# A change to a kernel

A Trainium2 kernel in raw Bass. Each change is traced through the code before it is run; then its result is given, and at the end why.

## The inputs

From the reference program:

~~~python
D_MODEL = 1024
BATCH = 1
SEQ = 256
DEPTH = 1
DEC_BATCH = 8
DEC_SEQ = 8
PAST_LEN = 2048
PAGE_SIZE = 128
D_MIX = D_MODEL
H_A = 4
DK_A = D_MIX // 2 // H_A
DV_A = D_MIX // 2 // H_A
H_B = 4
DV_B = D_MIX // 2 // H_B
DK_B = DV_B // 2
CONV_W = 4
CONV_CH = H_A * (2 * DK_A + DV_A)
CHUNK = 64
N_EXPERTS = 32
TOP_K = 4
D_FF = D_MODEL
SWIGLU_LIMIT = 7.0
SWIGLU_ALPHA = 1.702
MOE_BLOCK = 128
PLE_DIM = 256
EPS = 1e-6
NEG = -1e30
SPLITS = (CONV_CH, H_A * DV_A, H_A, H_A,
          H_B * DK_B, H_B * DK_B, H_B * DV_B, H_B * DV_B, H_B, H_B)
IN_W = sum(SPLITS)
kernel_name = "hymba_gdn_mlstm_moe_ple_step"
~~~

## The kernel

This version passes the check below. Parts that the changes do not touch are left out, as marked.

~~~python
from contextlib import ExitStack
import concourse.bass as bass
from concourse import mybir
F32 = mybir.dt.float32
I32 = mybir.dt.int32
F32R = mybir.dt.float32r
ALU = mybir.AluOpType
ACT = mybir.ActivationFunctionType
AX = mybir.AxisListType.X
P = 128
D = 1024
KD = D // P
FF = 1024
H = 4
DK = 128
# ... lines 16 to 18 left out
NSEQ = 8
LS = 8
TP = 256
NTOK = TP + NSEQ * LS
# ... lines 23 to 40 left out
XCS = CW - 1 + LS
XC = XCW + NSEQ * XCS
# ... lines 43 to 48 left out
def build(nc, a, o):
    with ExitStack() as ctx:
        sems = {}
        def sb(name, shape, dt=F32):
            return ctx.enter_context(nc.sbuf_tensor(name, shape, dt))
        def sem(name):
            if name not in sems:
                sems[name] = ctx.enter_context(nc.semaphore(name))
            return sems[name]
# ... lines 58 to 60 left out
        xT = sb("xT", [P, KD, NTOK])
        Sf = sb("Sf", [P, NSEQ * H * DK])
        S = Sf[:, :].rearrange("p (s h v) -> p s h v", s=NSEQ, h=H)
        Cs = sb("Cs", [P, NSEQ, 2, DK + 1])
        SC = sb("SC", [P, 15, H * P])
        ident = sb("ident", [P, P])
        ones = sb("ones", [P, P])
        upto = sb("upto", [P, P])
        upto_s = sb("upto_s", [64, 64])
        before = sb("before", [P, P])
        seg_s = sb("seg_s", [64, 64])
        negU = sb("negU", [P, P])
        negU_s = sb("negU_s", [64, 64])
        negL = sb("negL", [P, P])
        negL_s = sb("negL_s", [64, 64])
        lastr = sb("lastr", [P, P])
        lastr_s = sb("lastr_s", [64, 64])
        inds = sb("inds", [64, NSEQ])
        inds4 = sb("inds4", [64, 4])
        lasts = sb("lasts", [64, NSEQ])
        iota_i = sb("iota_i", [P, SL], I32)
        iota_s = sb("iota_s", [P, SL])
        prow = sb("prow", [77, P])
        pcol = sb("pcol", [P, 77])
        bc16 = sb("bc16", [P, 16])
        rbias = sb("rbias", [P, NE])
        g16 = sb("g16", [P, 3, 16])
        z8 = sb("z8", [P, 3, 8])
        t8 = sb("t8", [P, 3, 8])
        gl8 = sb("gl8", [P, 3, 8])
        coef = sb("coef", [P, 8])
        beta = sb("beta", [P, 3, H])
        igc = sb("igc", [P, 3, H])
        gcb = sb("gcb", [P, 3, 8])
        gto = sb("gto", [P, 3, 8])
        ex = sb("ex", [P, 3, 12])
        kco = sb("kco", [P, 3, H])
        glx = sb("glx", [64, NSEQ, 8])
        egx = sb("egx", [P, NSEQ, 8])
        ms = sb("ms", [P, 3, 12, H])
        st = sb("st", [P, 3, 2, H])
        fx = sb("fx", [64, NSEQ, H])
        ftp = sb("ftp", [P, NSEQ, 2])
# ... lines 104 to 109 stand in the diff
        w16 = sb("w16", [P, KD, 32])
        stack = sb("stack", [P, 32])
        rw = sb("rw", [P, KD, NE])
        lg = sb("lg", [P, 3, NE])
        posb = sb("posb", [P, 3, NB])
        gateb = sb("gateb", [P, 3, NB])
        etabf = sb("etabf", [P, NB])
        etab = sb("etab", [P, NB], I32)
        ntotf = sb("ntotf", [P, 1])
        ntot = sb("ntot", [P, 1], I32)
        MPREV, MCUM, MT, MNEW, DEN, RDEN, EINT, EMT, WL, FT = range(10)
        PB = [ctx.enter_context(nc.psum_tensor(f"bank{i}", [P, 512], F32)) for i in range(8)]
        at = 0
        def take(n):
            nonlocal at
            at += n
            return ring[:, at - n:at]
        qkv = take(NCH * NTOK).rearrange("p (c t) -> p c t", c=NCH)
        assert at <= 2 * SLOTW
        at = 2 * SLOTW
        qm = take(H * NTOK).rearrange("p (h t) -> p h t", h=H)
        kp = take(2 * NTOK).rearrange("p (q t) -> p q t", q=2)
        Sp = take(H * DK).rearrange("p (h v) -> p h v", h=H)
        Cp = take(2 * (DK + 1)).rearrange("p (q v) -> p q v", q=2)
        va = [take(H * (DK + 1)).rearrange("p (h v) -> p h v", h=H) for t in range(2)]
        assert at <= 4 * SLOTW
        at = 4 * SLOTW
        xcf = take(NCH * XC)
        xc = xcf.rearrange("p (c t) -> p c t", c=NCH)
        szo = take(8 * NTOK).rearrange("p (c t) -> p c t", c=8)
        lvl = take(7 * P).rearrange("p (l x) -> p l x", l=7)
        va.append(take(H * (DK + 1)).rearrange("p (h v) -> p h v", h=H))
        assert at <= NGU * SLOTW
        wbuf = [ring[:, (8 + 2 * i) * SLOTW:(10 + 2 * i) * SLOTW].rearrange("p (k n) -> p k n", k=KD) for i in range(2)]
        wo = ring[:, 8 * SLOTW:12 * SLOTW].rearrange("p (k n) -> p k n", k=KD)
        wple = ring[:, 8 * SLOTW:12 * SLOTW].rearrange("p (k n) -> p k n", k=KD)
        fgain = ring[:, 4 * SLOTW:4 * SLOTW + D]
        srow = ring[:, 10 * SLOTW:11 * SLOTW]
        xs = XS[:, :, :].rearrange("p t d -> p (t d)")
        vexp = [xs[0:64, 512 * i:512 * i + 512].rearrange("p (s v) -> p s v", s=4) for i in range(H)]
        crow = xcf[0:27, 0:NCH * P]
        scf = SC[:, :, :].rearrange("p b x -> p (b x)")
# ... lines 152 to 168 left out
        def strip_rows(g):
            return strips[:, g:g + H, 24:280].rearrange("p h (s c) -> p h s c", c=32)[:, :, :, 0:LS]
        def strip(g, i):
            return strips[:, g, 24 + 32 * i - LS * (i % 4):56 + 32 * i - LS * (i % 4)]
# ... lines 173 to 197 left out
        gT = etake(NTOK)
# ... lines 199 to 207 left out
        lgp = scf[:, 2048:2048 + NTOK]
        ptk = scf[:, 3072:3072 + 3 * PLE].rearrange("p (t d) -> p t d", t=3)
        pT = scf[:, 3840:3840 + 2 * NTOK].rearrange("p (k t) -> p k t", k=2)
# ... lines 211 to 251 left out
        def _(sp):
# ... lines 253 to 260 left out
            for g, (_, c0) in enumerate(GROUPS):
# ... lines 262 to 270 left out
                if g == 1:
# ... lines 272 to 274 left out
                    for s in range(NSEQ):
                        sp.dma_start(ms[LS * s:LS * s + LS, 2, MPREV, :], a["state_mlstm_m"][0, s:s + 1, :].to_broadcast([LS, H]))\
                            .then_inc(sem("S_in"), 16)
                    sp.dma_start(Cs[:, :, :, 0:DK].rearrange("p s q v -> p (s q) v"),
                                 a["state_mlstm_c"].rearrange("o s (q h) k v -> (h k) (o s q) v", h=2)).then_inc(sem("C_in"), 16)
                    sp.dma_start(Cs[:, :, :, DK:DK + 1].rearrange("p s q v -> p (s q) v"),
                                 a["state_mlstm_n"].rearrange("o s (q h) (k u) -> (h k) (o s q) u", h=2, u=1),
                                 allow_slow_non_contiguous=True).then_inc(sem("C_in"), 16)
                    sp.dma_start(gmoe[:, :, :].rearrange("p h (j i) -> p h j i", i=2),
                                 a["norm_moe_g"].rearrange("o (h j p i) -> p (o h) j i", h=2, j=2, i=2)).then_inc(sem("rw_in"), 16)
                    sp.dma_start(rbias[:, :], a["router_b"].to_broadcast([P, NE])).then_inc(sem("rw_in"), 16)
                    sp.dma_start(rw[:, :, :], a["router_w"].rearrange("o (k p) n -> p (o k) n", p=P)).then_inc(sem("rw_in"), 16)
            sp.wait_ge(sem("proj"), sum(x < 6 for x, _ in PROD))
            sp.dma_start(wo[:, 4:8, :], w_out[:, 4:8, :]).then_inc(sem("wo_in"), 16)
            sp.wait_ge(sem("proj"), len(PROD))
            sp.dma_start(wo[:, 0:4, :], w_out[:, 0:4, :]).then_inc(sem("wo_in"), 16)
            sp.wait_ge(sem("wqS_ps"), 1)
            sp.wait_ge(sem("strips"), 2)
            load_pair(sp, 0, 0)
            sp.wait_ge(sem("Sp_done"), 2)
            sp.dma_start(o["gdn_p"][0, 0].rearrange("h k v -> k h v"), Sp).then_inc(sem("p_stored"), 16)
            sp.wait_ge(sem("Cp_done"), 2)
            sp.dma_start(o["c_p"].rearrange("o b (q h) k v -> (h k) (o b q) v", h=2), Cp[:, :, 0:DK]).then_inc(sem("p_stored"), 16)
            sp.dma_start(o["n_p"].rearrange("o b (q h) (k u) -> (h k) (o b q) u", h=2, u=1), Cp[:, :, DK:DK + 1],
                         allow_slow_non_contiguous=True).then_inc(sem("p_stored"), 16)
            sp.wait_ge(sem("mnew"), 2)
            sp.dma_start(o["m_p"][0], ms[0:1, 1, MNEW, :]).then_inc(sem("out"), 16)
            sp.wait_ge(sem("p_stored"), 48)
            sp.wait_ge(sem("kb_ps"), 3)
            load_pair(sp, 0, 2)
            sp.wait_ge(sem("wqS_ps"), 2)
            load_pair(sp, 0, 4)
            sp.wait_ge(sem("mix"), 6)
            for t in range(3):
                sp.dma_start(ptk[0:ROWS[t], t, :], tok_dram(p_in, t)).then_inc(sem("p_in"), 16)
            sp.dma_start(plw, a["ple_w"].rearrange("o (k p) n -> p (o k) n", p=P)).then_inc(sem("p_in"), 16)
            sp.wait_ge(sem("Ss_done"), H)
            sp.dma_start(o["gdn_s"].rearrange("o s h k v -> k (o s h) v"), S.rearrange("p s h v -> p (s h) v"))\
                .then_inc(sem("S_stored"), 16)
            sp.wait_ge(sem("vx"), H + 2)
            load_pair(sp, 0, 6)
            sp.wait_ge(sem("x1_ps"), 5)
            for c in range(NGU, NCK, 2):
# ... lines 318 to 335 stand in the diff
            with sp.Fori(0, rest) as i:
                b = i + 1
                e = sp.value_load(etab[0:1, bass.ds(b + 1, 1)], min_val=0, max_val=NE - 1)
                for c in range(0, NGU, 2):
                    sp.wait_ge(sem("w_used"), used(b, c + 1))
                    load_pair(sp, e, c)
                e = sp.value_load(etab[0:1, bass.ds(b, 1)], min_val=0, max_val=NE - 1)
                for c in range(NGU, NCK, 2):
                    sp.wait_ge(sem("w_used"), used(b, c + 1))
                    load_pair(sp, e, c)
            e = sp.value_load(etab[0:1, bass.ds(last_b, 1)], min_val=0, max_val=NE - 1)
            for i in range(0, NDN, 2):
                sp.wait_ge(sem("w_used"), used(last_b, i + 1))
                sp.dma_start(ring[:, i * SLOTW:(i + 2) * SLOTW], w_dn[e, :, i // 2, :]).then_inc(sem(f"w_full{i}"), 16)
            w_ple = a["ple_gate_w"].rearrange("o (k p) n -> p (o k) n", p=P)
            for i in range(NDN):
                sp.wait_ge(sem("w_used"), used(last_b, NGU + i))
                sp.dma_start(wple[:, 2 * i:2 * i + 2, :], w_ple[:, 2 * i:2 * i + 2, :]).then_inc(sem("ple_in"), 16)
            sp.dma_start(fgain, a["final_norm_g"].rearrange("(o d) -> o d", o=1).to_broadcast([P, D])).then_inc(sem("fgain_in"), 16)
            sp.wait_ge(sem("y_ready"), 1)
            sp.dma_start(y_out[1], X[0:64, 2, :]).then_inc(sem("out"), 16)
            sp.wait_ge(sem("y_ready"), 2)
            sp.dma_start(y_out[0][0:P, :], X[:, 0, :]).then_inc(sem("out"), 16)
            for m in range(2):
                sp.wait_ge(sem("y_ready"), 3 + m)
# ... lines 361 to 367 stand in the diff
            def link(ins):
                n[0] += 1
                ins.then_inc(sem("pool_chain"), 1)
                pool.wait_ge(sem("pool_chain"), n[0])
            def keep(ap, pattern, base, cm, fill, op=ALU.is_ge):
                link(nc.gpsimd.affine_select(out=ap, in_=ap, compare_op=op, fill=fill, base=base, pattern=pattern,
                                             channel_multiplier=cm))
            def fill(ap, v):
                link(nc.gpsimd.memset(ap, v))
            fill(ident[:], 0.0)
            keep(ident[:], [[-1, P]], 0, 1, 1.0, ALU.not_equal)
            nc.gpsimd.memset(ones[:], 1.0).then_inc(sem("consts"), 1)
            fill(epsc[:, 0:1], EPS)
            fill(epsc[:, 1:2], float(DK) * EPS)
            fill(mhalf[:], -0.5)
            fill(xc[:, :, 0:CW - 1], 0.0)
            for t in range(3):
                fill(va[t][:, :, DK:DK + 1], 1.0)
            fill(qm, 0.0)
            fill(g16[:], 0.0)
            fill(w16[:, :, 16:32], 0.0)
            fill(gcb[:], 0.0)
            fill(gto[:], 0.0)
            fill(nst[:], 1.0)
            fill(lg[:], 0.0)
            fill(XS[64:128, 2, :], 0.0)
            nc.gpsimd.memset(ms[:], 0.0).then_inc(sem("consts"), 1)
            def rsqrt(ready, count, done, out, in_):
                pool.wait_ge(sem(ready), count)
                sh = list(in_.shape)
                e = mhalf[0:sh[0], :] if len(sh) == 2 else None
                nc.gpsimd.tensor_tensor(out, in_, e.to_broadcast(sh), ALU.pow).then_inc(sem(done), 1)
            for t in range(3):
                rsqrt("ms0", t + 1, "rs0", nst[0:ROWS[t], 2, t:t + 1], nst[0:ROWS[t], 1, t:t + 1])
            def segments(ap, cols=False):
                v = ap if cols else ap.rearrange("p (s i) -> p s i", s=NSEQ)
                z = [] if cols else [[0, LS]]
                keep(v, [[-LS, NSEQ]] + z, 0, 1, 0.0)
                keep(v, [[LS, NSEQ]] + z, LS - 1, -1, 0.0)
            fill(upto[:], 1.0)
            keep(upto[:], [[1, P]], 0, -1, 0.0)
            fill(seg_s[:], 1.0)
# ... lines 410 to 426 left out
            keep(lasts[:], [[-LS, NSEQ]], -(LS - 1), 1, 1.0, ALU.not_equal)
            fill(lastr_s[:], 0.0)
            keep(lastr_s[:].rearrange("p (s i) -> p s i", s=NSEQ), [[-LS, NSEQ], [0, LS]], -(LS - 1), 1, 1.0, ALU.not_equal)
# ... lines 430 to 440 left out
            for i, c in enumerate(order):
# ... lines 442 to 444 left out
                nc.gpsimd.tensor_tensor(SC[:, 4 + i % 2, 0:NTOK], qkv[:, c, :], qkv[:, c, :], ALU.mult).then_inc(sem("sq"), 1)
# ... lines 446 to 451 left out
            for t in range(3):
                for i in range(2):
                    R = ROWS[t]
                    rsqrt("hms", 2 * t + i + 1, "hrs", ms[0:R, t, 10 + i, :], st[0:R, t, i, :])
# ... lines 456 to 458 left out
            for t in range(3):
                R = ROWS[t]
                rsqrt("ms", 1 + t, "rs", nst[0:R, 2, t:t + 1], nst[0:R, 1, t:t + 1])
            for i in range(6):
                t = [2, 0, 1, 2, 0, 1][i]
                rsqrt("ms", 4 + i, "rs", nst[0:ROWS[t], 2, t:t + 1], nst[0:ROWS[t], 1, t:t + 1])
        @block.tensor
        def _(pe):
            mm = nc.tensor.matmul
            turn = nc.tensor.transpose
# ... lines 469 to 472 left out
            for c in range(NCH):
                turn(PB[1][:, 24 * c:24 * c + 24], srow[0:24, c * P:c * P + P], ident[0:24, 0:24])
            for c in range(16):
                last = turn(PB[2][:, NE * c:NE * c + NE], srow[32:64, spread(c, 4)], ident[32:64, 32:64])
            last.then_inc(sem("rows_used"), 1)
            pe.wait_ge(sem("params_in"), 16 * 6)
            turn(PB[0][:, 0:77], prow[:, :], ident[0:77, 0:77]).then_inc(sem("pcolT"), 1)
            def turn_x():
                for t in range(3):
                    R = ROWS[t]
                    pe.wait_ge(sem("xs"), t + 1)
                    for hb in range(2):
# ... lines 485 to 487 left out
                        for k in range(4):
                            c = 4 * hb + k
                            last = turn(PB[4 + i % 2][:, k * P:k * P + R], XS[0:R, t, c * P:c * P + P], ident[0:R, 0:R])
                        last.then_inc(sem("xsT"), 1)
            def turn_rows_x(t, banks):
                R = ROWS[t]
                for hb in range(2):
                    for k in range(4):
                        c = 4 * hb + k
                        last = turn(PB[banks[hb]][:, k * P:k * P + R], X[0:R, t, c * P:c * P + P], ident[0:R, 0:R])
# ... lines 498 to 503 left out
            for i in range(2):
                for g in range(4):
                    last = mm(PB[0][32 * g:32 * g + 32, 0:NTOK], w16[:, 4 * i + g, :], xT[:, 4 * i + g, :], start=(i == 0), stop=(i == 1),
                              skip_group_check=True)
            last.then_inc(sem("g16_ps"), 1)
            def project(j, k):
# ... lines 510 to 520 left out
                else:
                    ins = mm(out[:, 0:NTOK], w[:, k, c * P:c * P + P], xT[:, k, :], start=(k == 0), stop=(k == KD - 1))
# ... lines 523 to 530 left out
            def norm_pair(p):
                if p == 0:
                    pe.wait_ge(sem("rows_out"), 2)
                for i in (2 * p, 2 * p + 1):
# ... lines 535 to 537 left out
                    mm(PB[1 + i % 2][:, 0:NTOK], ones[:], SC[:, 4 + i % 2, 0:NTOK], start=True, stop=True).then_inc(sem("nrm"), 1)
# ... lines 539 to 564 left out
            for c in range(NCH):
                turn(bank(3 + c // 4, 27, c % 4, P), SC[:, 14, 27 * c:27 * c + 27], ident[:]).then_inc(sem("cnewT"), 1)
            fill(KD)
            def prepare(t):
# ... lines 569 to 578 left out
                for h in range(H):
                    last = turn(bank(3, R, h, P), qkv[:, 4 + h, tk], ident[:])
                last.then_inc(sem("kqv_ps"), 1)
                for h in range(H):
                    last = turn(bank(4, R, h, P), qkv[:, 8 + h, tk], ident[:])
                last.then_inc(sem("kqv_ps"), 1)
            def turn_decay(t):
                R = ROWS[t]
                pe.wait_ge(sem("P1"), t + 1)
                for h in range(H):
                    last = turn(bank(5, R, h, R), B_P1[t][0:R, h, 0:R], ident[0:R, 0:R])
                last.then_inc(sem("A_ps"), 1)
            def invert_y(t, l, b):
                R = ROWS[t]
                for h in range(H):
                    last = mm(bank(b, R, h, R), B_A[t][0:R, h, 0:R], ident[0:R, 0:R] if l == 0 else B_W[t][0:R, h, 0:R],
                              start=True, stop=True)
                last.then_inc(sem("Y_ps"), 1)
            def invert_tw(t, l, b):
                R = ROWS[t]
                Tl = [ident[0:R, 0:R] if l == 0 else B_T[t][0:R, h, 0:R] for h in range(H)]
# ... lines 600 to 605 left out
            def sample_step(n):
# ... lines 607 to 616 left out
                elif n == 2:
                    for h in range(H):
                        turn(out(0, h), B_P1[2][0:64, h, :], ident[0:64, 0:64])
                    for h in range(H):
                        last = mm(out(1, h), qkv[:, 4 + h, tk], qkv[:, h, tk], start=True, stop=True)
                elif n in (3, 4):
                    for h in range(H):
                        last = turn(bank(7, 64, h, P), qkv[:, (4 if n == 3 else 8) + h, tk], ident[:])
                else:
                    l, second = divmod(n - 5, 2)
                    for h in range(H):
                        Tl = ident[0:64, 0:64] if l == 0 else B_T[2][0:64, h, :]
                        if not second:
                            last = mm(out(0, h), B_A[2][0:64, h, :], ident[0:64, 0:64] if l == 0 else B_W[2][0:64, h, :],
# ... lines 631 to 643 left out
            pe.wait_ge(sem("A"), 1)
# ... lines 645 to 647 left out
            pe.wait_ge(sem("A"), 2)
# ... lines 649 to 704 left out
            def gdn_state_sample():
                pe.wait_ge(sem("wT"), 2)
                pe.wait_ge(sem("S_in"), 16 + 16 * NSEQ)
# ... lines 708 to 737 left out
            def gdn_turn(t):
                R = ROWS[t]
                pe.wait_ge(sem("on"), t + 1)
                for h in range(H):
                    last = turn(bank(1 if t < 2 else 3, P, h, R), B_ON[t][0:R, h, :], ident[0:R, 0:R])
                last.then_inc(sem("mixT_ps"), 1)
            def m_scores(t):
# ... lines 745 to 750 left out
                for q in range(2):
                    last = turn(bank(6, R, q, P), kp[:, q, tk], ident[:])
                last.then_inc(sem("kb_ps"), 1)
            def m_old_state_sample():
# ... lines 755 to 757 left out
                for q in range(2):
                    for j in range(4):
                        for hh in range(2):
                            for g in range(2):
                                i = 4 * g + j
                                last = mm(PB[1][64 * hh + 32 * g:64 * hh + 32 * g + 32, 129 * q:129 * q + 129],
                                          strip(2 * H + 2 * q + hh, i), Cs[:, i, q, :], start=(j == 0), stop=(j == 3),
                                          skip_group_check=True)
                last.then_inc(sem("qC_ps"), 1)
            def m_last_max(t):
                pe.wait_ge(sem("mt"), t + 1)
                mm(PB[7][0:ROWS[t], 0:H], lastr[:] if t < 2 else lastr_s[:], ms[0:ROWS[t], t, MT, :], start=True, stop=True)\
                    .then_inc(sem("mnew_ps"), 1)
            def m_turn_scores(t):
                R = ROWS[t]
                pe.wait_ge(sem("s"), t + 1)
                for h in range(H):
                    last = turn(bank(5, R, h, R), M_S[0:R, h, 0:R], ident[0:R, 0:R])
                last.then_inc(sem("sT_ps"), 1)
            def m_num(t):
                R = ROWS[t]
                pe.wait_ge(sem("sT"), t + 1)
                pe.wait_ge(sem("mnew"), t + 1)
# ... lines 781 to 798 left out
            def m_forget_sample():
                pe.wait_ge(sem("fx"), 1)
                mm(PB[6][:, 0:NSEQ * H], ones[0:64, :], fx[:].rearrange("p s h -> p (s h)"), start=True, stop=True)\
                    .then_inc(sem("ft_ps"), 1)
            def m_update_sample(q):
# ... lines 804 to 809 left out
                if q == 0:
                    for i in range(4):
                        last = mm(PB[3][:, NTOK + NSEQ * (i // 2):NTOK + NSEQ * (i // 2) + NSEQ], M_KW[0:64, i, :], inds[:, :],
                                  start=(i % 2 == 0), stop=(i % 2 == 1), skip_group_check=True)
                last.then_inc(sem("dC_ps"), 1)
            def m_turn(t):
                R = ROWS[t]
                pe.wait_ge(sem("hn"), t + 1)
                for h in range(H):
                    last = turn(bank(7, P, h, R), M_ON[t][0:R, h, :], ident[0:R, 0:R])
# ... lines 820 to 878 left out
            for t in range(3):
                R = ROWS[t]
                for k in range(2):
                    last = turn(PB[3 + 3 * k][:, OFF[t]:OFF[t] + R], ptk[0:R, t, P * k:P * k + P], ident[0:R, 0:R])
            last.then_inc(sem("turned"), 1)
            gdn_state_update(2)
            pe.wait_ge(sem("x1"), 4)
            pe.wait_ge(sem("taken"), TAKEN["pT"])
# ... lines 887 to 903 left out
            router_part(6, 256, NTOK)
# ... lines 905 to 921 left out
            pe.wait_ge(sem("Cs_done"), 2)
# ... lines 923 to 931 left out
                .then_inc(sem("turned"), 1)
# ... lines 933 to 941 left out
            def turn_rows(b):
                pe.wait_ge(sem("xrow"), b + 1)
                for j in range(4):
                    last = turn(PB[7][:, P * j:P * j + P], xrow[:, spread(j, 2)], ident[:, :])
                last.then_inc(sem("xg_ps"), 1)
            def turn_select(b, bank):
                pe.wait_ge(sem("selg"), b + 1)
                for t in range(3):
                    last = turn(PB[bank][:, P * t:P * t + P], SELG[:, t, :, :].rearrange("p h s -> p (h s)"), ident[:, :])
# ... lines 951 to 957 left out
                    for d in range(2 if t == 2 else 1):
                        for h in range(2):
                            r = (h + d) % 2
                            out = PB[Y_BANKS[t][h]]
                            if t < 2:
                                last = mm(out[:, :], SELT[SL * h:SL * h + SL, P * t:P * t + P], yS[SL * h:SL * h + SL, :],
                                          start=True, stop=True)
                            else:
                                last = mm(out[64 * r:64 * r + 64, 0:256], SELT[SL * h:SL * h + SL, 256:320],
                                          yS[SL * h:SL * h + SL, 256 * r:256 * r + 256], start=True, stop=True, skip_group_check=True)
                    last.then_inc(sem("x2_ps"), 1)
            def up_chunk(b, c):
                if c % 2 == 0:
                    pe.wait_ge(sem(f"w_full{c}"), 16 * b + 16)
                w = slot(c)
                for j in range(2):
                    for h in range(2):
                        last = mm(PB[j][SL * h:SL * h + SL, :], xg[:, c % 4, c // 4, :], w[:, FF * h + 512 * j:FF * h + 512 * j + 512],
                                  start=(c == 0), stop=(c == NGU - 1), skip_group_check=True)
                last.then_inc(sem("w_used"), 1)
            def down_chunk(b, c, at):
                if c % 2 == 0:
                    pe.wait_ge(sem(f"w_full{at}"), 16 * b + (16 if at == c else 32))
                w = slot(at)
                for kk in range(2):
                    for h in range(2):
                        last = mm(PB[4][SL * h:SL * h + SL, :], act_t[:, 2 * (c - NGU) + kk, :], w[:, D * kk + 512 * h:D * kk + 512 * h + 512],
                                  start=(c == NGU and kk == 0), stop=(c == NCK - 1 and kk == 1), skip_group_check=True)
                last.then_inc(sem("w_used"), 1)
            def turn_hidden(b):
                pe.wait_ge(sem("hS"), b + 1)
                if not (type(b) is int and b == 0):
                    pe.wait_ge(sem("up"), b)
                for m in range(KD):
                    last = turn(PB[2 + m // 4][:, P * (m % 4):P * (m % 4) + P], hS[:, spread(m, 4)], ident[:, :])
                last.then_inc(sem("hT_ps"), 1)
            def down(b):
                pe.wait_ge(sem("act"), b + 1)
                for c in range(NGU, NCK):
                    down_chunk(b, c, c)
            def expert(b, age):
                pe.wait_ge(sem("xg"), b + 1)
                for c in range(NGU):
                    up_chunk(b, c)
                    if age == 0 and c == 2:
# ... lines 1003 to 1008 stand in the diff
                        gather(b + 1, age)
                if age >= 2:
                    pe.wait_ge(sem("x2"), 6 * (b - 2) + 7)
                if age >= 1:
                    down(b - 1)
                turn_rows(b + 1)
                if age >= 1:
                    turn_select(b - 1, 5)
                turn_hidden(b)
            pe.wait_ge(sem("XN"), 3)
            pe.wait_ge(sem("pw"), 1)
            ple_part_sample()
            gather(0)
            turn_rows(0)
            pe.wait_ge(sem("pw"), 6)
            pe.wait_ge(sem("Cs_done"), 3)
            expert(0, 0)
            expert(1, 1)
            rest = pe.value_load(ntot[0:1, 0:1], min_val=NE - 2, max_val=NB - 3)
            with pe.Fori(0, rest) as i:
                expert(i + 2, 2)
            last_b = rest + 1
            SUMB = [(5, 6), (7, 3), (0, 1)]
            def sum_slots(t, start, stop):
                for h in range(2):
                    last = mm(PB[SUMB[t][h]][0:ROWS[t], :], SELT[SL * h:SL * h + SL, OFF[t]:OFF[t] + ROWS[t]],
                              yS[SL * h:SL * h + SL, :], start=start, stop=stop, skip_group_check=True)
                return last
            def sum_bias(t):
                for n in range(2):
                    mm(PB[SUMB[t][n]][0:ROWS[t], :], gT[0:NE, OFF[t]:OFF[t] + ROWS[t]], bdr[:, 512 * n:512 * n + 512],
                       start=False, stop=False, skip_group_check=True)
            pe.wait_ge(sem("selT"), rest + 1)
            pe.wait_ge(sem("yS"), rest + 1)
            pe.wait_ge(sem("x2"), 6 * rest + 1)
            pe.wait_ge(sem("taken"), TAKEN["gT"])
            pe.wait_ge(sem("bdr_in"), 16)
            for t in (0, 2):
                sum_slots(t, True, False)
                sum_bias(t)
            pe.wait_ge(sem("xg"), last_b + 2)
            pe.wait_ge(sem("up"), last_b + 1)
# ... lines 1051 to 1088 left out
        def _(act):
# ... lines 1090 to 1111 left out
            A(pcol[:, :], PB[0][:, 0:77], ACT.Copy).then_inc(sem("pcol"), 1)
            act.wait_ge(sem("rows_used"), 1)
            for w in range(CW - 1):
                last = A(xc[:, :, XCW + w::XCS], PB[1][:, 0:24 * NCH].rearrange("p (c s w) -> p c s w", c=NCH, w=CW - 1)[:, :, :, w],
                         ACT.Copy)
            last.then_inc(sem("rows_out"), 1)
            A(bgu[:].rearrange("p c e -> p (c e)"), PB[2][:, :], ACT.Copy).then_inc(sem("rows_out"), 1)
# ... lines 1119 to 1127 left out
            def proj_out(j):
# ... lines 1129 to 1132 left out
                if name in ("k", "q", "v"):
                    ch = {"q": 0, "k": 4, "v": 8}[name] + c
                    A(xc[:, ch, CW - 1:XCW], src[:, 0:TP], ACT.Copy)
                    last = A(xc[:, ch, XCW:XC].rearrange("p (s x) -> p s x", s=NSEQ)[:, :, CW - 1:XCS],
                             src[:, TP:NTOK].rearrange("p (s x) -> p s x", s=NSEQ), ACT.Copy)
                elif name == "qkb" and c < 2:
                    A(qm[0:64, 2 * c, :], src[0:64, 0:NTOK], ACT.Copy, scale=DQ ** -0.5)
                    last = A(qm[64:128, 2 * c + 1, :], src[64:128, 0:NTOK], ACT.Copy, scale=DQ ** -0.5)
                elif name == "qkb":
                    last = A(kp[:, c - 2, :], src[:, 0:NTOK], ACT.Copy)
                elif name == "vb":
                    R = ROWS[c]
                    last = A(va[c][0:R, :, 0:DK], src[0:R, :].rearrange("p (h v) -> p h v", h=H), ACT.Copy)
                elif name == "z":
                    act.wait_ge(sem("proj"), j + 1)
                    last = A(szo[:, c, :], src[:, 0:NTOK], ACT.Silu)
                else:
                    last = A(szo[:, 4 + c, :], src[:, 0:NTOK], ACT.Sigmoid)
# ... lines 1151 to 1156 left out
            def silu(i):
# ... lines 1158 to 1161 left out
                A(qkv[:, ch, TP:NTOK].rearrange("p (s x) -> p s x", s=NSEQ),
                  src[:, XCW:XC].rearrange("p (s x) -> p s x", s=NSEQ)[:, :, 0:LS], ACT.Silu).then_inc(sem("silu"), 1)
            def roots(p):
                for i in (2 * p, 2 * p + 1):
# ... lines 1166 to 1169 left out
                    A(SC[:, 2 + i % 2, 0:NTOK], PB[1 + i % 2][:, 0:NTOK], ACT.Sqrt, bias=epsc[:, 1:2] if q else epsc[:, 0:1],
                      scale=float(DK) if q else 1.0).then_inc(sem("nrm_out"), 1)
# ... lines 1172 to 1175 left out
            for j in range(LATE):
                if j == 18:
                    act.wait_ge(sem("rows_stored"), 32)
                if 18 <= j <= 21:
                    ins = A(strips[:, 3 * (j - 18):3 * (j - 17), :].rearrange("p g c -> p (g c)"), ones[:, 0:1].to_broadcast([P, 3 * 280]),
                            ACT.Copy, scale=0.0)
                    if j == 21:
                        ins.then_inc(sem("strips"), 1)
                if j == 22:
                    act.wait_ge(sem("strips"), 1)
                    A(strip_rows(0), qkv[:, 0:H, 256:320].rearrange("p h (s i) -> p h s i", i=LS), ACT.Copy)
                    A(strip_rows(2 * H), qm[:, :, 256:320].rearrange("p h (s i) -> p h s i", i=LS), ACT.Copy).then_inc(sem("strips"), 1)
# ... lines 1188 to 1203 left out
                if j == 13:
                    act.wait_ge(sem("silu"), NCH)
                    act.wait_ge(sem("conv"), NCH)
                    for c in range(3):
                        act.wait_ge(sem("cnewT"), 4 * c + 4)
                        A(crow[0:27, 512 * c:512 * c + 512], PB[3 + c][0:27, :], ACT.Copy).then_inc(sem("crow"), 4)
            def ps(b, R, w):
                return PB[b][0:R, :].rearrange("p (h x) -> p h x", h=H)[:, :, 0:w]
            def take_weights(t):
                act.wait_ge(sem("wT_ps"), t)
                if t == 1:
                    A(B_WT[1][:, :, :], ps(2, P, P), ACT.Copy, scale=-1.0).then_inc(sem("wT"), 1)
                else:
                    A(strip_rows(H), ps(2, P, 64).rearrange("p h (s i) -> p h s i", i=LS), ACT.Copy, scale=-1.0).then_inc(sem("wT"), 1)
            def take_values(t):
# ... lines 1219 to 1224 left out
                A(B_VN[t][0:R, :, :], src, ACT.Copy).then_inc(sem("vnew"), 1)
            def take_scores(t):
                R = ROWS[t]
                act.wait_ge(sem("sT_ps"), t + 1)
                A(M_ST[0:R, :, 0:R], ps(5, R, R), ACT.Copy).then_inc(sem("sT"), 1)
            def decay_scores(t):
                R = ROWS[t]
                act.wait_ge(sem("marg"), t + 1)
                A(ms[0:R, t, EINT:EMT + 1, :], ms[0:R, t, EINT:EMT + 1, :], ACT.Exp).then_inc(sem("mexp"), 1)
                A(M_P[0:R, :, 0:R], M_P[0:R, :, 0:R], ACT.Exp).then_inc(sem("pexp"), 1)
            def decay_weights(t):
                R = ROWS[t]
                act.wait_ge(sem("warg"), t + 1)
                A(ms[0:R, t, WL:FT + 1, :], ms[0:R, t, WL:FT + 1, :], ACT.Exp).then_inc(sem("wexp"), 1)
# ... lines 1239 to 1241 left out
            A(Sp, ps(3, P, P), ACT.Copy).then_inc(sem("Sp_done"), 1)
# ... lines 1243 to 1248 left out
            A(Cp, PB[4][:, 0:258].rearrange("p (q v) -> p q v", q=2), ACT.Copy).then_inc(sem("Cp_done"), 1)
# ... lines 1250 to 1259 left out
            for h in range(H):
                for s in range(NSEQ):
                    last = A(S[:, s, h, :], S[:, s, h, :], ACT.Copy, scale=egx[:, s, h:h + 1])
# ... lines 1263 to 1265 left out
            for q in range(2):
                for s in range(NSEQ):
                    last = A(Cs[:, s, q, :], Cs[:, s, q, :], ACT.Copy, scale=ftp[:, s, q:q + 1])
# ... lines 1269 to 1271 left out
            for t in range(3):
                act.wait_ge(sem("x1"), 2 * t + 2)
                if t > 0:
                    act.wait_ge(sem("ss"), 3 + t)
                squares(t, junk).then_inc(sem("ss"), 1)
                if t == 0:
                    act.wait_ge(sem("turned"), TURNED["pT_ps"])
                    for k in range(2):
                        last = A(pT[:, k, :], PB[3 + 3 * k][:, 0:NTOK], ACT.Copy)
                    last.then_inc(sem("taken"), 1)
            act.wait_ge(sem("dS_ps"), 2 + H)
            for t in range(3):
                A(XS[0:ROWS[t], t, :], X[0:ROWS[t], t, :], ACT.Copy).then_inc(sem("XN"), 1)
            def ple_out(t):
                R = ROWS[t]
                for n in range(2):
                    act.wait_ge(sem("pw_ps"), 2 * t + n + 1)
                    r0 = 64 * n if t == 2 else 0
                    A(pw[t][0:R, 512 * n:512 * n + 512], PB[PW_BANKS[t][n]][r0:r0 + R, :], ACT.Copy).then_inc(sem("pw"), 1)
            act.wait_ge(sem("S_stored"), 16)
            ple_out(0)
            act.wait_ge(sem("routed"), ROUTED["larg"])
            A(t3[1][:, :, :], t3[1][:, :, :], ACT.Exp).then_inc(sem("taken"), 1)
            ple_out(1)
            def take_rows(b):
                act.wait_ge(sem("xrow_ps"), b + 1)
                A(xrow, PB[7][:, :], ACT.Copy).then_inc(sem("xrow"), 1)
            def take_hidden(b):
                act.wait_ge(sem("w_used"), used(b, NGU - 1))
                A(hS[:, 0:512], PB[0][:, :], ACT.Copy)
                A(hS[:, 512:1024], PB[1][:, :], ACT.Copy).then_inc(sem("hS"), 1)
            def take_select(b, bank):
                act.wait_ge(sem("selT_ps"), b + 1)
                A(SELT, PB[bank][:, 0:3 * P], ACT.Copy).then_inc(sem("selT"), 1)
            def take_y(b):
                act.wait_ge(sem("w_used"), used(b + 1, NCK - 1))
                A(yS, PB[4][:, :], ACT.Copy).then_inc(sem("yS"), 1)
            def gate(b):
                act.wait_ge(sem("gt"), b + 1)
                A(sg, gt, ACT.Sigmoid, scale=ALPHA).then_inc(sem("sig"), 1)
            def expert(b, age):
                if age >= 1:
                    gate(b - 1)
# ... lines 1315 to 1320 stand in the diff
                    take_y(b - 1)
                    take_select(b - 1, 5)
            take_rows(0)
            ple_out(2)
            expert(0, 0)
            expert(1, 1)
            rest = act.value_load(ntot[0:1, 0:1], min_val=NE - 2, max_val=NB - 3)
            with act.Fori(0, rest) as i:
                expert(i + 2, 2)
            last_b = rest + 1
            gate(last_b)
            take_select(last_b, 2)
            act.wait_ge(sem("w_used"), NCK * last_b + NCK)
            A(yS, PB[4][:, :], ACT.Copy).then_inc(sem("yS"), 1)
            SUMB = [(5, 6), (7, 3), (0, 0)]
            for i in range(3):
                t = LAST_ORDER[i]
                act.wait_ge(sem("x1"), 6 + 2 * i + 2)
                squares(t, XS[:, t, :]).then_inc(sem("ss"), 1)
            for i in range(6):
                t, m = LAST_ORDER[i // 2], i % 2
                R = ROWS[t]
                act.wait_ge(sem("gate_ps"), i + 1)
                act.wait_ge(sem("rs"), 3 + i // 2 + 1)
                if i >= 2:
                    act.wait_ge(sem("x3"), i - 1)
                r0 = 64 if i == 1 else 0
                A(gsc[i % 2][0:R, :], PB[SUMB[t][m]][r0:r0 + R, :], ACT.Sigmoid, scale=nst[0:R, 2, t:t + 1]).then_inc(sem("gate"), 1)
                if i < 4 and m == 1:
                    act.wait_ge(sem("x3"), i + 1)
                    squares(t, XS[:, t, :]).then_inc(sem("ss"), 1)
                if i >= 4:
                    act.wait_ge(sem("x3"), i + 1)
                    A(XS[:, 1, 512 * m:512 * m + 512], X[:, 1, 512 * m:512 * m + 512], ACT.Square, scale=1.0 / 32.0,
                      accum_out=nst[:, 0, m:m + 1]).then_inc(sem("ss"), 1)
        @block.vector
        def _(dve):
            V = nc.vector
            n = [0]
            def link(ins):
                n[0] += 1
                ins.then_inc(sem("dve_chain"), 1)
# ... lines 1363 to 1372 left out
            def mean_square(i, t):
                R = ROWS[t]
                dve.wait_ge(sem("ss"), i)
                tell(V.tensor_scalar(nst[0:R, 1, t:t + 1], nst[0:R, 0, t:t + 1], 1.0 / D, EPS, ALU.mult, ALU.add), "ms")
# ... lines 1377 to 1388 left out
            tell(V.tensor_reduce(stack[:, :], ident[:, :].rearrange("p (g e) -> p e g", g=4), AX, ALU.add), "stack")
# ... lines 1390 to 1394 left out
            tell(V.tensor_copy(SC[:, 6, 0:NTOK], PB[0][:, 0:NTOK]), "g16_part")
# ... lines 1396 to 1411 left out
            tell(V.tensor_tensor(glx[:, :, :], bc(gl8[0:64, 2, :], 1, NSEQ), bc(inds[:, :], 2, 8), ALU.mult), "gl8")
            dve.wait_ge(sem("rows_out"), 1)
            L = XC - (CW - 1)
            def unit_length(p):
                for i in (2 * p, 2 * p + 1):
                    ch = 4 + i if i < 4 else i - 4
                    dve.wait_ge(sem("nrm_out"), i + 1)
                    r = SC[:, 2 + i % 2, 0:NTOK]
# ... lines 1420 to 1450 left out
            tell(V.tensor_copy(new[:, :, 3:27].rearrange("p c (s w) -> p c s w", w=3),
                               xc[:, :, XCW:XC].rearrange("p c (s x) -> p c s x", s=NSEQ)[:, :, :, LS:XCS]), "cnew")
# ... lines 1453 to 1457 left out
            def prepare(t):
# ... lines 1459 to 1462 left out
                tell(V.tensor_tensor(B_DG[t][0:R, :, 0:R], bc(ident[0:R, 0:R], 1, H), bc(gcb[0:R, t, 0:4], 2, R), ALU.mult), "diag")
# ... lines 1464 to 1480 left out
                tell(V.tensor_tensor(B_A[t][0:R, :, 0:R], ps(5, R), bc(beta[0:R, t, :], 2, R), ALU.mult), "A")
# ... lines 1482 to 1486 left out
            def invert_tw(t, l, n, b):
# ... lines 1488 to 1490 left out
                old = [bc(ident[0:R, 0:R], 1, H)] * 2 if l == 0 else [B_T[t][0:R, :, 0:R], B_W[t][0:R, :, 0:R]]
# ... lines 1492 to 1494 left out
            def sample_step(step):
# ... lines 1496 to 1512 left out
                else:
# ... lines 1514 to 1516 left out
                    else:
                        old = [bc(ident[0:64, 0:64], 1, H)] * 2 if l == 0 else [B_T[2][0:64, :, :], B_W[2][0:64, :, :]]
# ... lines 1519 to 1524 left out
            tell(V.tensor_tensor(B_DG[2][0:64, :, :], bc(ident[0:64, 0:64], 1, H), bc(gcb[0:64, 2, 0:4], 2, 64), ALU.mult), "diag")
# ... lines 1526 to 1536 left out
            def mv(t, i):
                return ms[0:ROWS[t], t, i, :]
            def moments(t, i, src):
# ... lines 1540 to 1542 left out
                tell(V.tensor_scalar(st[0:R, t, i, :], st[0:R, t, i, :], 1.0 / DK, EPS, ALU.mult, ALU.add), "hms")
            def normed(t, i, src, out, name):
                R = ROWS[t]
                dve.wait_ge(sem("hrs"), 2 * t + i + 1)
                tell(V.tensor_tensor(out[0:R, :, :], src[0:R, :, :], bc(ms[0:R, t, 10 + i, :], 2, DK), ALU.mult), name)
# ... lines 1548 to 1567 left out
            def gdn_state(t):
                dve.wait_ge(sem("Sp_done"), 1)
                link(V.tensor_tensor(Sp, Sp, bc(ex[:, 1, 8:12], 2, DK), ALU.mult))
                dve.wait_ge(sem("dS_ps"), 2)
                tell(V.tensor_tensor(Sp, Sp, ps(3, P, P), ALU.add), "Sp_done")
            def gdn_spread(h):
                tell(V.tensor_tensor(vexp[h][:, :, :], bc(B_VN[2][0:64, h, :], 1, 4), bc(inds4[:, :], 2, DK), ALU.mult), "vx")
# ... lines 1575 to 1579 left out
            def m_diag(t):
                R = ROWS[t]
                tell(V.tensor_tensor(M_DG[0:R, :, 0:R], bc(ident[0:R, 0:R], 1, H), bc(igc[0:R, t, :], 2, R), ALU.mult), "diag")
                if t == 1:
                    V.tensor_copy(mv(1, MPREV), mv(0, MNEW))
                if t == 2:
                    dve.wait_ge(sem("S_in"), 16 + 16 * NSEQ)
# ... lines 1587 to 1604 left out
            def m_weights(t):
                R = ROWS[t]
                dve.wait_ge(sem("mnew_ps"), t + 1)
                tell(V.tensor_copy(mv(t, MNEW), PB[7][0:R, 0:H]), "mnew")
                dve.wait_ge(sem("mnew"), t + 1)
                V.tensor_tensor(mv(t, WL), igc[0:R, t, :], mv(t, MNEW), ALU.subtract)
                link(V.tensor_tensor(mv(t, FT), mv(t, MPREV), mv(t, MNEW), ALU.subtract))
                tell(V.tensor_tensor(ms[0:R, t, WL:FT + 1, :], ms[0:R, t, WL:FT + 1, :], bc(gto[0:R, t, 4:8], 1, 2), ALU.add), "warg")
            def m_keys(t):
# ... lines 1614 to 1618 left out
                for hh in range(2):
                    ins = V.tensor_tensor(M_KW[0:R, hh::2, 64 * hh:64 * hh + 64],
                                          PB[6][0:R, 0:256].rearrange("p (q x) -> p q x", q=2)[:, :, 64 * hh:64 * hh + 64],
                                          bc(ms[0:R, t, WL, hh::2], 2, DQ), ALU.mult)
                tell(ins, "kw")
            def m_out(t):
# ... lines 1625 to 1629 left out
                if t == 2:
                    for hh in range(2):
                        ins = V.tensor_tensor(M_NUM[0:64, hh::2, :],
                                              PB[1][64 * hh:64 * hh + 64, 0:258].rearrange("p (q v) -> p q v", q=2),
                                              bc(ms[0:64, 2, EINT, hh::2], 2, DK + 1), ALU.mult)
                    link(ins)
                for q in range(2):
# ... lines 1637 to 1640 left out
                    else:
                        if t == 1:
                            link(V.tensor_tensor(dst, PB[5 + q][0:R, 0:258].rearrange("p (h v) -> p h v", h=2),
                                                 bc(ms[0:R, t, EINT, 2 * q:2 * q + 2], 2, DK + 1), ALU.mult))
# ... lines 1645 to 1647 left out
                link(V.scalar_tensor_tensor(mv(t, DEN), M_NUM[0:R, :, DK], -1.0, M_NUM[0:R, :, DK], ALU.mult, ALU.max))
                link(V.tensor_tensor(mv(t, DEN), mv(t, DEN), mv(t, EMT), ALU.max))
                link(V.reciprocal(mv(t, RDEN), mv(t, DEN)))
                link(V.tensor_tensor(M_N[0:R, :, :], M_NUM[0:R, :, 0:DK], bc(mv(t, RDEN), 2, DK), ALU.mult))
                moments(t, 1, M_N[0:R, :, :])
            def m_state(t):
                src = PB[4][:, 0:258].rearrange("p (q v) -> p q v", q=2)
                V.tensor_copy(ftp[0:64, 0, :], ms[0:64, 1, FT, 0::2])
                link(V.tensor_copy(ftp[64:128, 0, :], ms[64:128, 1, FT, 1::2]))
                dve.wait_ge(sem("Cp_done"), 1)
                link(V.tensor_tensor(Cp, Cp, bc(ftp[:, 0, :], 2, DK + 1), ALU.mult))
                dve.wait_ge(sem("dC_ps"), 2)
                tell(V.tensor_tensor(Cp, Cp, src, ALU.add), "Cp_done")
            def m_spread(q):
                for hh in range(2):
                    ins = V.tensor_tensor(vexp_m[2 * q + hh][:, :, :], bc(va[2][0:64, 2 * q + hh, 0:DK], 1, 4), bc(inds4[:, :], 2, DK), ALU.mult)
                tell(ins, "vx")
            def m_add(q):
                dve.wait_ge(sem("decayed"), H + q + 1)
                dve.wait_ge(sem("dC_ps"), 3 + q)
                for n in range(2):
                    ins = V.tensor_tensor(Cs[:, 4 * n:4 * n + 4, q, 0:DK], Cs[:, 4 * n:4 * n + 4, q, 0:DK],
                                          PB[CS_BANKS[q][n]][:, :].rearrange("p (s v) -> p s v", s=4), ALU.add)
                tell(ins, "Cs_done")
            def m_add_sums():
                dve.wait_ge(sem("decayed"), H + 2)
                tell(V.tensor_tensor(nrow[:, :, :], Cs[:, :, :, DK],
                                     PB[3][:, NTOK:NTOK + 2 * NSEQ].rearrange("p (q s) -> p s q", q=2), ALU.add), "Cs_done")
# ... lines 1676 to 1709 left out
            tell(V.tensor_tensor(fx[:, :, :], bc(ms[0:64, 2, FT, :], 1, NSEQ), bc(lasts[:, :], 2, H), ALU.mult), "fx")
# ... lines 1711 to 1718 left out
            for hh in range(2):
                ins = V.tensor_copy(ftp[64 * hh:64 * hh + 64, :, :],
                                    PB[6][64 * hh:64 * hh + 64, 0:NSEQ * H].rearrange("p (s h) -> p s h", h=H)[:, :, hh::2])
# ... lines 1722 to 1747 left out
            for i, (b, c0, c1) in enumerate(((3, 0, 256), (6, 256, NTOK))):
# ... lines 1749 to 1777 left out
            dve.wait_ge(sem("taken"), TAKEN["lexp"])
# ... lines 1779 to 1783 left out
            dve.wait_ge(sem("turned"), TURNED["pos_ps"])
# ... lines 1785 to 1860 left out
            for k in range(2, -(-NTOK // SL)):
# ... lines 1862 to 1931 left out
            tell(V.tensor_scalar(nst[:, 1, 1:2], nst[:, 0, 0:1], nst[:, 0, 1:2], EPS, ALU.add, ALU.add), "ms")
# ... lines 1933 to 1940 left out
_OUTS = [("y_p", (1, TP, D)), ("y_s", (NSEQ, LS, D)), ("conv_p", (1, 1, CW - 1, NCH * P)), ("gdn_p", (1, 1, H, DK, DK)),
         ("c_p", (1, 1, H, DQ, DK)), ("n_p", (1, 1, H, DQ)), ("m_p", (1, 1, H)),
         ("conv_s", (1, NSEQ, CW - 1, NCH * P)), ("gdn_s", (1, NSEQ, H, DK, DK)), ("c_s", (1, NSEQ, H, DQ, DK)),
         ("n_s", (1, NSEQ, H, DQ)), ("m_s", (1, NSEQ, H))]
# ... lines 1945 to 1960 left out
~~~

## The check

Each version is built for the chip and then run in the instruction-level simulator with its race detector on. The run must end, and the outputs must be finite and agree with the reference within bounds. A version can fail by a data race, a semaphore race, a deadlock, NaN or inf, wrong values, a read of memory that it has not written, or a refusal by the build. The simulator fills memory that was never written with NaN and refuses most reads of bytes that still belong to an earlier tile. The race detector takes semaphore waits and drains, with what follows from them, as order. Queue order serves between TensorE's matmuls and transposes, except in the row-tile case below; on another engine it does not order a compute instruction's write after an earlier compute instruction's read, whatever the distance. It also counts as data races, when nothing orders them, two engines on one PSUM bank and 32-partition quadrant, reads included; two matmuls from different row tiles of one tiling mode into one bank and quadrant; and two Pool instructions in which different Q7 cores both read or both write the same 16 partitions, the cores being counted from each operand's start partition. A wait on an engine's compute instruction covers its earlier compute instructions. Most reads of SBUF or PSUM bytes last written under another tensor's name are refused, padding included.

## Change 1, to the kernel above

~~~diff
--- before.py
+++ after.py
@@ -104,6 +104,7 @@
         nst = sb("nst", [P, 4, 3])
         gmoe = sb("gmoe", [P, 2, 4])
         nrow = sb("nrow", [P, NSEQ, 2])
+        nT = sb("nT", [2 * NSEQ, P])
         mhalf = sb("mhalf", [P, 1])
         epsc = sb("epsc", [P, 2])
         bgu = sb("bgu", [P, 16, NE])
@@ -318,18 +319,16 @@
                 load_pair(sp, 0, c)
             sp.wait_ge(sem("lg_part"), 2)
             sp.dma_start(bdr, a["expert_b_down"].rearrange("o e n -> (o e) n")).then_inc(sem("bdr_in"), 16)
+            sp.wait_ge(sem("mnew"), 3)
+            sp.dma_start(o["m_s"][0], ms[0:LS * NSEQ:LS, 2, MNEW, :]).then_inc(sem("out"), 16)
+            sp.wait_ge(sem("Cs_done"), 3)
+            sp.dma_start(o["c_s"].rearrange("o s (q h) k v -> (h k) (o s q) v", h=2),
+                         Cs[:, :, :, 0:DK].rearrange("p s q v -> p (s q) v")).then_inc(sem("C_stored"), 16)
             for c in range(0, NGU, 2):
                 sp.wait_ge(sem("w_used"), used(0, c + 1))
                 load_pair(sp, 1, c)
-            sp.wait_ge(sem("mnew"), 3)
-            for s in range(NSEQ):
-                sp.dma_start(o["m_s"][0, s:s + 1, :], ms[LS * s:LS * s + 1, 2, MNEW, :]).then_inc(sem("out"), 16)
-            sp.wait_ge(sem("Cs_done"), 3)
-            sp.dma_start(o["c_s"].rearrange("o s (q h) k v -> (h k) (o s q) v", h=2),
-                         Cs[:, :, :, 0:DK].rearrange("p s q v -> p (s q) v")).then_inc(sem("C_stored"), 16)
-            sp.dma_start(o["n_s"].rearrange("o s (q h) (k u) -> (h k) (o s q) u", h=2, u=1),
-                         nrow[:, :, :].rearrange("p s (q u) -> p (s q) u", u=1), allow_slow_non_contiguous=True)\
-                .then_inc(sem("out"), 16)
+            sp.wait_ge(sem("n_turned"), 1)
+            sp.dma_start(o["n_s"].rearrange("o s (q h) k -> (o s q) (h k)", h=2), nT[:, :]).then_inc(sem("out"), 16)
             sp.wait_ge(sem("routed"), ROUTED["tables"])
             rest = sp.value_load(ntot[0:1, 0:1], min_val=NE - 2, max_val=NB - 3)
             last_b = rest + 1
@@ -361,7 +360,7 @@
                 sp.dma_start(y_out[0][P:2 * P, 512 * m:512 * m + 512], X[:, 1, 512 * m:512 * m + 512]).then_inc(sem("out"), 16)
             sp.wait_ge(sem("C_stored"), 16)
             sp.wait_ge(sem("S_stored"), 16)
-            sp.wait_ge(sem("out"), 16 * (2 + NSEQ + 4))
+            sp.wait_ge(sem("out"), 16 * (3 + 4))
         @block.gpsimd
         def _(pool):
             n = [0]
@@ -1003,6 +1002,7 @@
                         for t in range(3):
                             last = turn(PB[2][0:NE, OFF[t]:OFF[t] + ROWS[t]], gateb[0:ROWS[t], t, 0:NE], ident[0:ROWS[t], 0:ROWS[t]])
                         last.then_inc(sem("turned"), 1)
+                        turn(PB[2][0:2 * NSEQ, NTOK:NTOK + P], nrow[:, :, :].rearrange("p s q -> p (s q)"), ident[:]).then_inc(sem("n_ps"), 1)
                     if age >= 2 and c == 3:
                         scatter(b - 2)
                     if c == 5:
@@ -1315,6 +1315,8 @@
                 if age == 0:
                     act.wait_ge(sem("turned"), TURNED["gT_ps"])
                     A(gT[0:NE, :], PB[2][0:NE, 0:NTOK], ACT.Copy).then_inc(sem("taken"), 1)
+                    act.wait_ge(sem("n_ps"), 1)
+                    A(nT[:, :], PB[2][0:2 * NSEQ, NTOK:NTOK + P], ACT.Copy).then_inc(sem("n_turned"), 1)
                 take_rows(b + 1)
                 take_hidden(b)
                 if age >= 1:
~~~

### Trace

1. The diff, hunk by hunk.
- Hunk 1 adds SBUF tensor `nT`, shape [16, 128], fp32.
- Hunk 2 (SP queue) moves the `mnew` ≥ 3 wait, the `m_s` store, the `Cs_done` ≥ 3 wait and the `c_s` store ahead of the `load_pair(sp, 1, c)` loop. The eight `m_s` DMAs become one, with source `ms[0:LS * NSEQ:LS, 2, MNEW, :]`. The `n_s` store now reads `nT` behind a wait on the new semaphore `n_turned`.
- Hunk 3 changes the final wait on `out` from `16 * (2 + NSEQ + 4)` to `16 * (3 + 4)`.
- Hunk 4 (TensorE, `age == 0 and c == 2`) adds a transpose of `nrow` into `PB[2][0:16, 320:448]`, incrementing `n_ps`.
- Hunk 5 (ScalarE, `age == 0`) adds a wait on `n_ps` and a copy from that region into `nT`, incrementing `n_turned`.

2. The count on `out`. The old total is 16 × 14: `m_p` (1), `m_s` (8), `n_s` (1) and the `y_out` stores (1 + 1 + 2). The new total is `m_p`, `m_s`, `n_s` and four `y_out` stores, which is 7 DMAs, 112. `16 * (3 + 4)` is 112. The only printed wait on `out` is for the full count, so no partial count can be met by different increments.

3. Can the earlier SP waits close a cycle? `mnew` reaches 3 in `m_weights(2)` and `Cs_done` reaches 3 after `m_add(0)`, `m_add(1)` and `m_add_sums`. TensorE already has `pe.wait_ge(sem("Cs_done"), 3)` before `expert(0, 0)`, and the loads of expert 1 wait for `w_used` from expert 0. So `Cs_done` = 3 never depended on the loads that now follow it. SP has waited for `mix` ≥ 6 before this point. No cycle arises from the move.

4. Can `sp.wait_ge(sem("n_turned"), 1)` hang? `n_turned` needs `n_ps`, which TensorE gives at `c == 2` of `expert(0, 0)`. That needs the weights of expert 0, which SP issues earlier in its queue. ScalarE reaches the copy after `take_rows(0)`, `ple_out(2)` and the `gT` copy, none of which is printed as needing an SP instruction after the new wait. Both semaphores are incremented once, outside the `Fori` loops, and each is waited on at 1.

5. The merged `m_s` DMA. The source steps dim 0 by 8 over partitions 0, 8, …, 56, with 4 elements each, and the destination `o["m_s"][0]` is [8, 4]. These are the rows `LS * s` of the old loop. The Trainium skill, "DMA: Bandwidth & Descriptors", warns of non-leading dims that step partitions; here the step is in dim 0. Whether the builder accepts a step of 8 there, the Trainium skill does not say, so this stays open as a possible refusal. The read is ordered after the VectorE write of `MNEW` by `sp.wait_ge(sem("mnew"), 3)`.

6. Operands of the new transpose. The input is `nrow` as [128, 16], the identity is [128, 128], and the output is [16, 128] fp32 starting at partition 0. Columns 320 to 447 lie inside the 512 of the bank. `nrow` is written by `m_add_sums` with `tell(..., "Cs_done")`, and `pe.wait_ge(sem("Cs_done"), 3)` orders that write before the read.

7. Values. `nrow[(h k), s, q]` transposed gives row `2s + q` and column `64h + k`. The destination `"o s (q h) k -> (o s q) (h k)"` has the same row and column order, 16 × 128. `nT` is fully written by the ScalarE copy before the DMA, under `n_turned`. A transpose accumulates nothing here, and the `gT` data in columns 0 to 319 is left in place.

8. PSUM bank 2, TensorE side, for `b = 0`, `c = 2`. The queue holds three transposes:
`last = turn(PB[2][0:NE, OFF[t]:OFF[t] + ROWS[t]], ...)` for t = 0, 1, 2, covering columns 0 to 319. The shape of `g` rows in `stack` and the reference's `N_EXPERTS = 32` put `0:NE` at partitions 0 to 31.
Then `last.then_inc(sem("turned"), 1)` sits on the third transpose.
The new `turn(PB[2][0:2 * NSEQ, NTOK:NTOK + P], ...)` follows as a fourth instruction. It writes partitions 0 to 15 of bank 2, after the instruction that carries `turned`.

9. PSUM bank 2, ScalarE side. The order is `act.wait_ge(sem("turned"), TURNED["gT_ps"])`, then `A(gT[0:NE, :], PB[2][0:NE, 0:NTOK], ACT.Copy)`, then `act.wait_ge(sem("n_ps"), 1)`, then the `nT` copy.
Does anything order the `gT` copy against the fourth transpose?
- The `turned` wait covers the third transpose and earlier ones, not the fourth. The diff does not touch `TURNED`.
- The `n_ps` wait stands after the `gT` copy, so it orders only the `nT` copy.
- In the other direction, no TensorE wait stands between the increment of `turned` and the new transpose; the two lines are adjacent. The wait on `TAKEN["gT"]` is printed only after the loop.

So the ScalarE read of partitions 0 to 31, columns 0 to 319, and the TensorE write of partitions 0 to 15, columns 320 to 447, are unordered. Both fall in bank 2, quadrant 0. The Trainium skill, "PSUM — Partial Sum Buffer", states that two engines on one bank and quadrant collide even at disjoint columns. The check counts this pairing as a data race, and the missing order does not depend on timing.

10. Later use of bank 2. `turn_hidden(0)` writes `PB[2][:, 0:512]` after `pe.wait_ge(sem("hS"), 1)`. `hS` comes from `take_hidden(0)`, which ScalarE issues after the `nT` copy, and a wait on an engine's compute instruction covers its earlier compute instructions. That write-after-read is closed.

11. Earlier use of bank 2. The three `gT` transposes precede the new one in the same bank and quadrant, so whatever freed the bank for them covers it in queue order. The first line of the `c == 2` block and `PW_BANKS` are left out. The new transpose starts its operands at partition 0, as the three before it do.

12. Weighing. Counts, layout and waits on the SP queue close in steps 2 to 7. Step 5 leaves a possible refusal that the printed lines cannot decide, and it would come first if it existed. Step 9 is a fault present on every schedule, reached in `expert(0, 0)`: the `gT` copy and the new transpose share bank 2, quadrant 0, with no order between them. The forecast is that the race detector reports this PSUM bank conflict.

Verdict before the run: it fails with a data race (chance of passing: 5 in 100).

### Result

The version failed with a data race.

~~~text
PsumBankConflict: PSUM bank conflict (core 0): Activation READ(bank2) and the earlier PE WRITE(bank2) both use PSUM bank 2, partitions 0-31, and nothing orders them: the earlier instruction is PE instruction #952 and engine Activation is only synchronized with PE instructions through #951.
Prior Instruction I-1666 :  PE Matmult out=[dt.float32@bank2_set+320:[[512, 16], [1, 128]]] in=[dt.float32@ident_set:[[128, 128], [1, 128]], dt.float32@nrow_set:[[16, 128], [1, 16]]] start_tensor_calc=True stop_tensor_calc=True is_transpose=True tile_size=(128, 32) tile_position=(0, 0)  update:S[n_ps]++1
Current Instruction I-2393 : ACT Activation wait:S[turned]>=3 out=[dt.float32@SC_set+5568:[[7680, 32], [1, 320]]] in=[dt.float32@bank2_set:[[512, 32], [1, 320]], 0, 1, 0] func=ActivationFunctionType.Copy  update:S[taken]++1
~~~

## Trying a fix

Step 9 found this. PE instruction #952 is the new `nrow` transpose into `bank2` from column 320; the `gT` copy waits only for `turned` >= 3, which covers #951. ScalarE must wait for `n_ps` before its first read of bank 2, partitions 0-31.

~~~diff
--- before.py
+++ after.py
@@ -1315,6 +1315,6 @@
                 if age == 0:
                     act.wait_ge(sem("turned"), TURNED["gT_ps"])
+                    act.wait_ge(sem("n_ps"), 1)
                     A(gT[0:NE, :], PB[2][0:NE, 0:NTOK], ACT.Copy).then_inc(sem("taken"), 1)
-                    act.wait_ge(sem("n_ps"), 1)
                     A(nT[:, :], PB[2][0:2 * NSEQ, NTOK:NTOK + P], ACT.Copy).then_inc(sem("n_turned"), 1)
                 take_rows(b + 1)
~~~

With `n_ps` awaited first, all four transposes precede both ScalarE reads of bank 2, and `hS` still orders `turn_hidden(0)` after them. No count changes. The transpose precedes the wait without needing `gT`, so no cycle arises. Left to show are faults the first stop hid: the `m_s` source with its partition step of 8, the layout of `n_s`, or a left-out access to bank 2. Passing is likely. Chance of passing: 88 in 100.

The patched version passed the check.

The run confirms that the patch cures the fault: both ScalarE copies now follow the new transpose. It keeps the whole change and gives up only the `gT` copy's overlap with that transpose, which was the hazard. "ScalarE must wait for `n_ps`" is too strong: issuing the transpose before the one that carries `turned` would also serve. The patched version was not run on a chip.

## Why change 1 failed

The rule is the check's: two engines on one PSUM bank and quadrant need an order between them, even at disjoint columns. The Trainium skill, "PSUM — Partial Sum Buffer", agrees: the pair raises `PSUM_COLLISION`, and reads can return wrong data. A chip would be harmed whenever the two overlap (not run). Before the change the `gT` copy was safe, because the transpose carrying `turned` was the last write of that bank and quadrant before `turn_hidden(0)`, which waits for `hS`.

The trace in hindsight. The forecast before the first run was right, and step 9 decided it. The count of step 2 recounts to 14 DMAs before and 7 after, 112. The first run already settled the doubt of step 5: the build comes before the simulator, and the race message comes from the simulator, so the build had accepted the step of 8 partitions. The patched version keeps the merged `m_s` DMA, and its pass shows the values right in the simulator; it was not run on a chip. Step 8 took `NE` = 32 from the reference, its definition being left out; the message's 32 partitions confirm it. Step 11 is wrong that the first line of the `c == 2` block is left out: it is `for t in range(3):`, line 1003, printed in the diff. Steps 3, 4 and 11 rested partly on left-out lines, among them the earlier uses of bank 2. The trace named no second fault, and the patched version showed none.

To carry over. When an access to a PSUM bank and quadrant is added, look for an order, one way or the other, between it and each access there by another engine, reads included. A wait covers the compute instruction that carries the semaphore and the compute instructions before it on its engine, not one added after it; disjoint columns do not separate them.
